# A change to a kernel

A Trainium2 kernel in raw Bass for eight cores. Each change is traced through the code before it is run; then its result is given, and at the end why.

## The inputs

From the reference program:

~~~python
D_MODEL = 1024
BATCH = 1
SEQ = 1024
DEPTH = 1
CHUNK = 64
Q_BLOCK = 128
HEAD_DIM = 64
N_SB_HEADS = 8
N_FOX_HEADS = 8
SB_WIDTH = N_SB_HEADS * HEAD_DIM
FOX_WIDTH = N_FOX_HEADS * HEAD_DIM
N_BRANCHES = 2
D_FF = 2816
CONV_WIDTH = 3
EPS = 1e-6
OFF_SB = 0
OFF_FOX = OFF_SB + 3 * SB_WIDTH
OFF_FORGET = OFF_FOX + 3 * FOX_WIDTH
OFF_GATE = OFF_FORGET + N_FOX_HEADS
IN_COLS = OFF_GATE + N_BRANCHES * D_MODEL
kernel_name = "hybrid_stickbreak_fox_convffn"
_drawn_inputs = setup_inputs
def setup_inputs(seed: int = 0) -> dict:
    key = jax.random.key(seed)
    ks = jax.random.split(key, 16)
    nrm = lambda k, shape, fan_in: jax.random.normal(k, shape, jnp.float32) * fan_in ** -0.5
    gain = lambda k, shape: 1.0 + 0.1 * jax.random.normal(k, shape, jnp.float32)
    return {
        "x": jax.random.normal(ks[0], (BATCH, SEQ, D_MODEL), jnp.float32),
        "g_mix": gain(ks[1], (DEPTH, D_MODEL)),
        "w_in": nrm(ks[2], (DEPTH, D_MODEL, IN_COLS), D_MODEL),
        "b_forget": jax.random.uniform(ks[3], (DEPTH, N_FOX_HEADS), jnp.float32, 1.0, 5.0),
        "b_gate": 0.01 * jax.random.normal(ks[4], (DEPTH, N_BRANCHES * D_MODEL), jnp.float32),
        "g_q": gain(ks[5], (DEPTH, HEAD_DIM)),
        "g_k": gain(ks[6], (DEPTH, HEAD_DIM)),
        "w_o_sb": nrm(ks[7], (DEPTH, SB_WIDTH, D_MODEL), SB_WIDTH),
        "w_o_fox": nrm(ks[8], (DEPTH, FOX_WIDTH, D_MODEL), FOX_WIDTH),
        "w_out": nrm(ks[9], (DEPTH, D_MODEL, D_MODEL), D_MODEL),
        "g_ffn": gain(ks[10], (DEPTH, D_MODEL)),
        "w_up": nrm(ks[11], (DEPTH, D_MODEL, 2 * D_FF), D_MODEL),
        "conv_w": nrm(ks[12], (DEPTH, CONV_WIDTH, 2 * D_FF), CONV_WIDTH),
        "conv_b": 0.01 * jax.random.normal(ks[13], (DEPTH, 2 * D_FF), jnp.float32),
        "w_down": nrm(ks[14], (DEPTH, D_FF, D_MODEL), D_FF),
    }
def setup_inputs(seed=0):
    import zlib
    import numpy as np
    out = dict(_drawn_inputs(seed))
    spreads = {}
    factors = {'b_gate': 25.936, 'g_q': 3.476, 'g_k': 3.37, 'conv_b': 8.0}
    for name, (base, spread) in spreads.items():
        noise = np.random.default_rng([zlib.crc32(name.encode()), seed]).standard_normal(out[name].shape)
        drawn = base * np.exp(spread * noise) if base else spread * noise
        out[name] = __import__('jax').numpy.asarray(drawn.astype(out[name].dtype))
    for name, factor in factors.items():
        out[name] = (out[name] * factor).astype(out[name].dtype)
    return out
~~~

## The kernel

This version passes the check below. Parts that the changes do not touch are left out, as marked.

~~~python
from contextlib import ExitStack
import concourse.bass as bass
from concourse import mybir
F32 = mybir.dt.float32
F32R = mybir.dt.float32r
ALU = mybir.AluOpType
ACT = mybir.ActivationFunctionType
NCORES = 8
P = 128
S = 1024
D = 1024
H = 8
# ... lines 13 to 16 left out
KT = D // P
TB = S // P
HALF = 512
# ... lines 20 to 23 left out
PAIRS = H // 2
W = 1024
RAWS, LATE_RAWS, RING = 6, 2, 3
WARM = 20
SB, FX = 0, 1
UNITS = 2 * (H + 1)
SB_HALO, FX_HALO = H, 2 * H + 1
# ... lines 31 to 38 left out
ORDER = [("v", SB, i) for i in range(4)]
# ... lines 40 to 54 left out
WIDX = {key: w for w, key in enumerate(ORDER)}
# ... lines 56 to 58 left out
ITEMS = []
for _i in range(4):
    ITEMS += [("x", 2 * _i), ("w", _i), ("x", 2 * _i + 1)]
ITEMS += [("w", w) for w in range(4, NW)]
ITEM_OF_W = {n: i for i, (kind, n) in enumerate(ITEMS) if kind == "w"}
ITEM_OF_X = {n: i for i, (kind, n) in enumerate(ITEMS) if kind == "x"}
def whole(w):
    return ORDER[w][0] in ("q", "gate", "branch", "out", "up")
SPLIT = [w for w in range(NW) if not whole(w)]
FIRST_DOWN = SPLIT.index(WIDX["down", 0])
def slot_of(w):
# ... lines 70 to 74 left out
        return ("ring", (FIRST_DOWN + late - RING - 2) % RING) if late < RING else ("x", late - RING)
    if RING <= n < RING + 2:
        return ("keys", n - RING)
# ... lines 78 to 90 stand in the diff
    if kind == "w" and whole(n):
        return None
    if kind == "x" or n < 4 or n >= WIDX["branch", 0] or ORDER[n] in (("k", 0), ("v", FX, 3)):
        return "vector"
    return "pool"
HIGH_COUNT = [sum(splitter(j) is not None for j in range(i + 1)) for i in range(len(ITEMS))]
LOW_COUNT = [sum(splitter(j) == splitter(i) for j in range(i + 1)) for i in range(len(ITEMS))]
def unit_index(a):
    return a if a < SB_HALO else a - 1
def build(nc, xt, wall, cols_in, mats_in, hmask_in, pad_in, out):
    cum_dram = nc.dram_tensor("neg_cum_forget", (H, S), F32, kind="Internal").ap()
    with ExitStack() as ctx:
# ... lines 103 to 106 left out
        def sem(name):
            return ctx.enter_context(nc.semaphore(name))
        raw = [sb(f"raw{j}", [P, W])[:] for j in range(RAWS)]
# ... lines 110 to 115 left out
        kk = sb("k_split", [P, 4, S], F32R)
# ... lines 117 to 126 left out
        stage_t = sb("stage", [P, KT * T])
        stage = [stage_t[:, HALF * c:HALF * c + HALF] for c in range(2)]
        o_t = sb("attn_out", [P, KT * T])
        o_full = o_t[:].rearrange("p (k t) -> p k t", k=KT)
        cum_t = sb("cum", [P, KT * T])
        cum = cum_t[:, 0:S]
# ... lines 133 to 137 left out
        halo_q = sb("halo_queries", [P, 2, HALO_AT + P], F32R)
# ... lines 139 to 150 left out
        gates_by = [t.rearrange("p (m b t) -> p m b t", m=n, b=2)[:, j] for t, n in (
            (prob_t[:, 3 * S - 6 * T:3 * S], 3), (qf_t[:], 2), (rms_t[:, 0:6 * T], 3)) for j in range(n)]
        gates = [gates_by[m // 2][:, m % 2, :] for m in range(2 * KT)]
        mix = cum_t[:].rearrange("p (k t) -> p k t", k=KT)
        h2 = rms_t[:].rearrange("p (k t) -> p k t", k=KT)
# ... lines 156 to 161 stand in the diff
        y_tmp = [stage_t[:, 2 * T * j:2 * T * (j + 1)].rearrange("p (b t) -> p b t", b=2) for j in range(4)]
        u_full = [stage_t[:, 4 * T + 2 * T * j:4 * T + 2 * T * (j + 1)].rearrange("p (c t) -> p c t", c=2) for j in range(2)]
        r2 = norm[:, 0:T]
# ... lines 165 to 168 left out
        pjb = [pj[:, 0:HALF], pj[:, HALF:]]
        tp, pv = tv[:, 0:HALF], tv[:, HALF:]
        turn_bank = [[t[:, 0:HALF], t[:, HALF:]] for t in sc]
        values_bank = [pv[:, 0:2 * P], pv[:, 2 * P:4 * P]]
        halo_ps = tp
        halo_low = [prob_t[:, 2 * S:2 * S + HALF], norm[:, 0:HALF]]
        halo_z = [cum_t[0:2 * H, 0:S], sc[FX_HALO % 2][0:2 * H, :]]
        v_bank = [pjb[0], pjb[1], sc[0][:, 0:HALF], sc[0][:, HALF:], sc[1][:, 0:HALF], sc[1][:, HALF:], tp, pjb[0]]
        q_bank = {SB: [sc[1][:, 0:HALF], sc[1][:, HALF:], tp, pjb[1]], FX: [pjb[0]] * PAIRS}
        trio = [t[:].rearrange("p (b n) -> p b n", b=2) for t in (pj, sc[0], sc[1])]
        out_bank = [trio[j][:, b, :] for j in (2, 0, 1) for b in range(2)]
        raw_in = [sem(f"raw_in{j}") for j in range(RAWS + LATE_RAWS)]
        w_high, low_v, low_g, w_used = sem("w_high"), sem("low_v"), sem("low_g"), sem("w_used")
        cols_sem, mats_sem, masks_sem, pad_sem = sem("cols_in"), sem("mats_in"), sem("masks_in"), sem("pad_in")
        ones_set, eps_set, gq_set = sem("ones_set"), sem("eps_set"), sem("gq_set")
        const_r, wf_high, wf_low = sem("const_r"), sem("wf_high"), sem("wf_low")
        squared, sq_added = sem("squared"), sem("sq_added")
        col_summed, row_summed, forget_done = sem("col_summed"), sem("row_summed"), sem("forget_done")
        col_ln, col_scale, row_ln, row_scale, own_scale = (sem(n) for n in ("col_ln", "col_scale", "row_ln", "row_scale", "own_sc"))
# ... lines 188 to 195 stand in the diff
        absd, expd, lned, summed, scanned, sb_w = (sem(n) for n in ("absd", "expd", "lned", "summed", "scanned", "sb_w"))
        fx_exp, inv_den, fx_w = sem("fx_exp"), sem("inv_den"), sem("fx_w")
        turned, pt_high, pt_low, pv_used = sem("turned"), sem("pt_high"), sem("pt_low"), sem("pv_used")
        half_out, o_sum, o_done = sem("half_out"), sem("o_sum"), sem("o_done")
        halo_q_set, halo_q_in, h_low, h_sum, h_masked = sem("halo_q_set"), sem("halo_q_in"), sem("h_low"), sem("h_sum"), sem("h_masked")
        hp_turned, hp_high, hp_low, hpv_done, hq_act, hq_dve, hq_picked, h_half, h_osum, h_odone = (sem(n) for n in (
            "hp_turned", "hp_high", "hp_low", "hpv_done", "hq_act", "hq_dve", "hq_picked", "h_half", "h_osum", "h_odone"))
        g_scaled, g_sig = sem("g_scaled"), sem("g_sig")
        y_mul, y_add = sem("y_mul"), sem("y_add")
        x_own_in, x2_done, x2_sq, ss_added, ss2, r2_ln, r2_done = (sem(n) for n in (
            "x_own_in", "x2_done", "x2_sq", "ss_added", "ss2", "r2_ln", "r2_done"))
        h2_done, u_normed = sem("h2_done"), sem("u_normed")
        u_tap2, u_tap1, u_conv, u_silu, a_full, a_high, a_low = (sem(n) for n in (
            "u_tap2", "u_tap1", "u_conv", "u_silu", "a_full", "a_high", "a_low"))
        half_done, out_copied, stored = sem("half_done"), [sem("out_copied0"), sem("out_copied1")], [sem("stored0"), sem("stored1")]
# ... lines 211 to 217 left out
        def low_done(i):
            return (low_g if splitter(i) == "pool" else low_v), LOW_COUNT[i]
        def split_ready(eng, w):
            eng.wait_ge(*low_done(ITEM_OF_W[w]))
        def prob(a):
            return prob_buf[2 if a == SB_HALO else a % 2]
# ... lines 224 to 230 left out
        def scores_of(a):
            return halo_z[(SB_HALO, FX_HALO).index(a)] if a in (SB_HALO, FX_HALO) else sc[a % 2][:]
        def halo_picked():
            return tp[:, 0:H * 33].rearrange("p (m e x) -> p m e x", e=2, x=33)[:, :, :, 0:32:8]
        def branch_of(a):
            return SB if a <= SB_HALO else FX
# ... lines 237 to 242 stand in the diff
        block = ctx.enter_context(nc.Block())
        @block.sync
        def _(sp):
            def load(i):
                j = RAW_PREV[i]
                if j is not None:
                    if splitter(j):
                        sp.wait_ge(*low_done(j))
                    else:
                        sp.wait_ge(w_used, ITEMS[j][1] + 1)
                    if ITEMS[j][0] == "x":
# ... lines 254 to 259 stand in the diff
            for i in range(3):
                load(i)
            sp.dma_start(mats[:], mats_in[:, 0:2, :]).then_inc(mats_sem, 16)
            sp.dma_start(stage_t[:, 0:2 * P].rearrange("p (a b) -> p a b", a=2), mats_in[:, 2:4, :]).then_inc(masks_sem, 16)
            sp.dma_start(hmask[:], hmask_in).then_inc(masks_sem, 16)
            sp.dma_start(o_t[0:H, 0:S], pad_in).then_inc(pad_sem, 16)
            for i in range(3, len(ITEMS)):
                if i == ITEM_OF_W[WIDX["k", 2]]:
                    sp.wait_ge(f_dve, 3)
                    sp.dma_start(cum_dram[:, :], cum[0:H, :]).then_inc(cum_stored, 16)
                if i == ITEM_OF_W[WIDX["out", 1]]:
                    sp.wait_ge(hq_picked, 2)
                    sp.dma_start(x_own, xt[:, :, OWN0:S].rearrange("k p t -> p k t")).then_inc(x_own_in, 16)
                load(i)
            sp.wait_ge(out_copied[1], 1)
            sp.dma_start(out[:, HALF:D], out_t[:, HALF:D]).then_inc(stored[1], 16)
            sp.wait_ge(stored[1], 16)
        @block.gpsimd
        def _(pool):
# ... lines 279 to 284 left out
            def halo_queries(p):
                pool.wait_ge(q_low, 3 if p >= PAIRS else 2 if p == PAIRS - 1 else 1)
                if p:
                    pool.wait_ge(halo_scored, p)
                else:
                    pool.wait_ge(halo_q_set, 1)
                for e in range(2):
                    at = halo_q[:, e, HALO_AT:HALO_AT + 64].rearrange("p (s k n) -> p s k n", s=2, n=8)[:, :, 0:HALO, 0]
                    o = pool.tensor_copy(at, qhl[:, p % PAIRS, e, :, 0:HALO].bitcast(F32))
                o.then_inc(halo_q_in, 1)
# ... lines 295 to 304 stand in the diff
        def _(pe):
            def plain(o, w, kts, moving, ready=None, first=0, last=KT - 1):
                i = ITEM_OF_W[w]
                pe.wait_ge(raw_in[RAW[i]], 16 * RAW_FILLS[i])
                for kt in kts:
                    if ready:
                        ready(kt)
                    mm = pe.matmul(o[:, 0:T], raw[RAW[i]][:, kt * P:(kt + 1) * P], moving[:, kt, :], start=kt == first, stop=kt == last)
# ... lines 313 to 318 left out
            def v_sb(t, kts):
                for kt in kts:
                    hi, lo = (a[:, HALF * (kt % 2):HALF * (kt % 2) + HALF] for a in parts(kt // 2))
                    mm = v_step(v_bank[t], t, kt, hi, lo, kt == 0, kt == KT - 1)
                    if t == TB - 1 and kt % 2 == 1:
                        mm.then_inc(w_used, 1)
# ... lines 325 to 331 left out
            def queries(br, p):
                w = WIDX["q", br, p]
                pe.wait_ge(own_scaled, KT)
                plain(q_bank[br][p], w, range(KT), x_scaled).then_inc(w_used, 1)
            def keys(p, c, kts):
                w = WIDX["k", p]
                split_ready(pe, w)
                hi, lo = (t.rearrange("p (k n) -> p k n", k=KT) for t in parts(w))
                for kt in kts:
                    xh, xl = (xhl[:, kt, s, HALF * c:HALF * c + HALF] for s in range(2))
                    pe.matmul(pjb[c], hi[:, kt, :], xh, start=kt == 0, stop=False)
                    pe.matmul(pjb[c], hi[:, kt, :], xl, start=False, stop=False)
                    mm = pe.matmul(pjb[c], lo[:, kt, :], xh, start=False, stop=kt == KT - 1)
                if kts[-1] == KT - 1:
                    mm.then_inc((k_half, w_used)[c], 1)
            def keys_norm(p, c):
                pe.wait_ge(k_sq, 2 * (p - PAIRS) + c + 1)
                if p == PAIRS:
                    pe.wait_ge(pt_high, 2 * H - 2)
                    pe.wait_ge(pt_low, 2 * H - 2)
                pe.matmul(norm_bank(p)[c], head_ones, norm[:, 0:HALF], start=True, stop=True).then_inc(k_norm, 1)
            def queries_norm():
                pe.wait_ge(q_sq, 1)
                pe.wait_ge(o_sum, 6)
                pe.wait_ge(h_sum, 1)
                pe.matmul(tp[:, 0:2 * T], head_ones, norm[:, 0:2 * T], start=True, stop=True)
# ... lines 358 to 365 stand in the diff
                if a >= 2:
                    pe.wait_ge(score_free, a - 1)
                    pe.wait_ge(pt_high, 2 * u - 2)
                    pe.wait_ge(pt_low, 2 * u - 2)
# ... lines 370 to 375 stand in the diff
                pe.matmul(o[:, S - P:S], identr[:], maskr[:, br, :], start=False, stop=True).then_inc(scored, 1)
            def score_halo(p):
                pe.wait_ge(halo_q_in, p + 1)
                if p == PAIRS:
                    pe.wait_ge(h_osum, 2)
                for a in heads_of(p):
                    h = unit_index(a) % H
                    for c in range(2):
                        at = HALO_AT - 64 * c - h
                        mm = pe.matmul(halo_ps, halo_q[:, h % 2, at:at + P], kk[:, k_slot(a), HALF * c:HALF * c + HALF],
                                       start=h == 0 and c == 0, stop=h == H - 1 and c == 1)
                mm.then_inc(halo_scored, 1)
# ... lines 388 to 391 left out
            def weights_ready(a):
                if branch_of(a) == SB:
                    pe.wait_ge(sb_w, a + 1)
                else:
                    pe.wait_ge(fx_w, a - SB_HALO)
# ... lines 397 to 402 left out
            def values(a):
# ... lines 404 to 408 left out
                for f in range(2):
                    pe.wait_ge(pt_high, 2 * u + f + 1)
                    pe.wait_ge(pt_low, 2 * u + f + 1)
# ... lines 412 to 436 left out
            def v_fx(n, kts=range(KT)):
# ... lines 438 to 441 left out
                elif n < 4:
                    pe.wait_ge(pt_high, 2 * H)
                    pe.wait_ge(pt_low, 2 * H)
# ... lines 445 to 448 left out
                for kt in kts:
# ... lines 450 to 453 left out
                    if t == TB - 1 and kt % 4 == 3:
                        mm.then_inc(w_used, 1)
                if t < TB - 1 and kts[-1] == KT - 1:
                    mm.then_inc(v_done, 1)
            def gate(m):
                w = WIDX["gate", m]
                if m < 9 and m % 3 != 1:
                    pe.wait_ge(k_ln, 2 * (m // 3 + 1) + 1 + GATE_BANK[m])
                else:
                    pe.wait_ge(g_scaled, max(n for n in range(m) if GATE_BANK[n] == GATE_BANK[m]) + 1)
                plain(pjb[GATE_BANK[m]], w, range(KT), x_scaled).then_inc(w_used, 1)
# ... lines 465 to 468 left out
            for part in range(3):
                if part == 1:
                    pe.wait_ge(*low_done(ITEM_OF_X[0]))
# ... lines 472 to 475 left out
            for kt in range(1, KT):
                pe.wait_ge(*low_done(ITEM_OF_X[kt]))
# ... lines 478 to 502 left out
            for p in range(PAIRS):
# ... lines 504 to 506 left out
                else:
                    pe.wait_ge(q_scaled, Q_AT[FX, p - 1] + 1)
                keys(p, 0, range(KT))
                if p == 0:
                    pe.wait_ge(f_summed, 2)
# ... lines 512 to 515 left out
                keys(p, 1, range(6))
                if p:
                    turn(a)
                keys(p, 1, range(6, KT))
                pe.wait_ge(k_staged, 2 * p + 1)
                queries(FX, p)
# ... lines 522 to 524 left out
                if p == 0:
                    pe.wait_ge(k_staged, 2)
                    queries(SB, PAIRS - 1)
# ... lines 528 to 535 stand in the diff
            pe.wait_ge(k_staged, 2 * PAIRS)
            keys(PAIRS, 1, range(6))
            turn(a)
            keys(PAIRS, 1, range(6, KT))
# ... lines 540 to 559 left out
            for p in range(PAIRS + 1, 2 * PAIRS):
# ... lines 561 to 566 left out
                keys(p, 0, range(KT))
                turn(a)
                if p == PAIRS + 1:
                    pe.wait_ge(v_low, 3 * TB)
                else:
# ... lines 572 to 584 stand in the diff
            gate(9)
            gate(10)
            turn(a)
            gate(11)
            values(a)
            turn(b)
            gate(12)
            values(b)
            gate(13)
            gate(14)
            halo_weigh(FX)
            gate(15)
            halo_values(FX)
            def branch(m, br):
                w = WIDX["branch", m]
                if m == 0:
                    pe.wait_ge(g_scaled, 2 * KT)
                elif m < 3:
                    pe.wait_ge(score_free, UNITS)
                    pe.wait_ge(pt_high, 4 * H)
                    pe.wait_ge(pt_low, 4 * H)
# ... lines 606 to 614 left out
            for m in range(KT):
                if m >= 3:
                    branch(m, SB)
                branch(m, FX).then_inc(w_used, 1)
# ... lines 619 to 629 left out
            for m in range(3):
                output(m, range(KT - 1, KT)).then_inc(w_used, 1)
            for m in range(3, KT):
                output(m, range(KT)).then_inc(w_used, 1)
# ... lines 634 to 637 left out
            def up(f, kts=range(KT)):
                for c in range(2):
# ... lines 640 to 649 left out
                    if kts[-1] == KT - 1:
                        mm.then_inc(w_used, 1)
            def down(f):
# ... lines 653 to 657 left out
                for c in range(2):
                    half = slice(HALF * c, HALF * c + HALF)
# ... lines 660 to 663 left out
                mm.then_inc(w_used, 1)
# ... lines 665 to 678 left out
        def _(act):
            high_at = [0]
            def square(i):
                w = ITEMS[i][1]
                act.activation(x_scaled[:, w, :], raw[RAW[i]][:, OWN0:S], ACT.Copy, scale=cols[:, CG_MIX + w:CG_MIX + w + 1]).then_inc(own_scaled, 1)
                if w >= 2:
                    act.wait_ge(sq_added, max(w - 2, 1))
                act.activation(prob_buf[w % 2], raw[RAW[i]], ACT.Square).then_inc(squared, 1)
            def high_to(n):
                for i in range(high_at[0], n):
# ... lines 689 to 692 left out
                    act.wait_ge(raw_in[RAW[i]], 16 * RAW_FILLS[i])
                    kind, w = ITEMS[i]
                    t = raw[RAW[i]]
                    if kind == "x":
                        act.activation(xhl[:, w, 0, :], t, ACT.Copy, scale=cols[:, CG_MIX + w:CG_MIX + w + 1]).then_inc(w_high, 1)
                    else:
                        if PREV[w] is not None:
                            act.wait_ge(w_used, PREV[w] + 1)
                        elif slot_of(w)[0] == "x":
                            act.wait_ge(w_used, WIDX["branch", 0])
                        act.activation(parts(w)[0], t, ACT.Copy).then_inc(w_high, 1)
# ... lines 704 to 708 left out
            def v_out(br, n):
                hh, t = divmod(n, TB)
                if br == SB:
                    if t < TB - 1:
                        act.wait_ge(v_done, t + 1)
                    else:
                        act.wait_ge(w_used, 4)
# ... lines 716 to 720 left out
                else:
                    act.wait_ge(w_used, WIDX["v", FX, 2 * hh] + 2)
# ... lines 723 to 725 left out
            def q_out(group):
# ... lines 727 to 732 left out
                for e, src in enumerate((slice(0, HD), slice(HD, P))):
                    for dst in (slice(0, HD), slice(HD, P)):
                        a = act.activation(qhl[dst, first:end, e, 0, :], qf[src, first:end, :], ACT.Copy)
                a.then_inc(q_high, 1)
            def k_out(p, c):
                if p < PAIRS:
                    act.wait_ge(k_staged, 2 * p + c + 1)
                else:
                    act.wait_ge(k_normed, 2 * (p - PAIRS) + c + 1)
                if p >= 2:
# ... lines 743 to 750 stand in the diff
                act.wait_ge(q_normed, 1)
                if n:
                    act.wait_ge(k_normed, n)
                act.activation(norm[:, 0:HALF], stage[c], ACT.Square).then_inc(k_sq, 1)
            def k_inverse(p, c):
                n = 2 * (p - PAIRS) + c
                act.wait_ge(k_norm, n + 1)
                act.activation(norm[:, 0:HALF], norm_bank(p)[c], ACT.Ln, scale=1.0 / HD, bias=eps).then_inc(k_ln, 1)
                act.wait_ge(k_ln, n + 1)
                act.activation(norm[:, 0:HALF], norm[:, 0:HALF], ACT.Exp, scale=-0.5).then_inc(k_inv, 1)
            def sb_exp(a):
                rows = slice(0, 2 * H if a == SB_HALO else P)
                if a == SB_HALO:
# ... lines 764 to 771 left out
            def sb_ln(a):
                rows = slice(0, 2 * H if a == SB_HALO else P)
                act.wait_ge(expd, a + 1)
                act.activation(prob(a)[rows, :], prob(a)[rows, :], ACT.Ln, bias=1.0).then_inc(lned, 1)
            def sb_end(a):
                rows = slice(0, 2 * H if a == SB_HALO else P)
                act.wait_ge(score_free, a + 1)
                act.activation(prob(a)[rows, :], prob(a)[rows, :], ACT.Exp).then_inc(sb_w, 1)
# ... lines 780 to 789 stand in the diff
                x = a - SB_HALO - 1
                rows = slice(0, 2 * H if a == FX_HALO else P)
# ... lines 792 to 799 stand in the diff
                    act.wait_ge(turned, k + 1)
                    if k >= 2:
                        act.wait_ge(pv_used, k - 1)
                    act.activation(pt[:, f, :, 0, :], turn_bank[a % 2][f].rearrange("p (k t) -> p k t", k=4), ACT.Copy).then_inc(pt_high, 1)
            def half_sum(a):
                u = unit_index(a)
                own, other = rows_of(a)
# ... lines 807 to 809 left out
                act.activation(otmp[own, :], values_bank[u % 2][other, :], ACT.Copy).then_inc(half_out, 1)
# ... lines 811 to 817 left out
            def halo_weights(br):
# ... lines 819 to 822 left out
                act.activation(pth[:, :, 0, :], tph, ACT.Copy).then_inc(hp_high, 1)
            def halo_copy(br):
                act.wait_ge(hpv_done, 2 * br + 1)
                act.activation(prob((SB_HALO, FX_HALO)[br])[0:4 * H, 0:HALF], tp[0:4 * H, :], ACT.Copy).then_inc(hq_act, 1)
            def halo_out(br):
# ... lines 828 to 832 left out
                act.activation(otmp_h[HD:P, :, :], pvh[0:HD, :, 1, :], ACT.Copy).then_inc(h_half, 1)
# ... lines 834 to 837 left out
            act.activation(wf[:, :, 0:4, :], wf_full, ACT.Copy).then_inc(wf_high, 1)
            high_to(13)
            act.wait_ge(col_summed, 1)
            act.activation(rcol, pv[:, 0:TB], ACT.Ln, scale=1.0 / D, bias=eps).then_inc(col_ln, 1)
# ... lines 842 to 848 left out
            act.activation(rms, sc[0][:], ACT.Ln, scale=1.0 / D, bias=eps).then_inc(row_ln, 1)
# ... lines 850 to 852 left out
            for c in range(2):
                act.wait_ge(forget_done, c + 1)
                act.activation(prob_buf[2][0:H, HALF * c:HALF * c + HALF], (pv, pjb[1])[c][4 * H:5 * H, :], ACT.Copy).then_inc(f_crossed, 1)
            act.wait_ge(f_scaled, 2)
            act.activation(prob_buf[2][0:H, :], prob_buf[2][0:H, :], ACT.Identity, bias=cols[0:H, C_BF:C_BF + 1]).then_inc(f_act, 1)
            act.wait_ge(f_act, 1)
            act.activation(cum[0:H, :], prob_buf[2][0:H, :], ACT.Abs).then_inc(f_act, 1)
            act.wait_ge(f_act, 2)
            act.activation(cum[0:H, :], cum[0:H, :], ACT.Exp, scale=-1.0).then_inc(f_act, 1)
            q_out(0)
            act.wait_ge(f_act, 3)
            act.activation(cum[0:H, :], cum[0:H, :], ACT.Ln, bias=1.0).then_inc(f_act, 1)
# ... lines 865 to 898 left out
            sb_ln(SB_HALO)
            sb_end(b)
            act.wait_ge(q_norm, 1)
            act.activation(norm[:, 0:2 * T], tp[:, 0:2 * T], ACT.Ln, scale=1.0 / HD, bias=eps)
            act.activation(norm[:, 2 * T:4 * T], pv[:, 0:2 * T], ACT.Ln, scale=1.0 / HD, bias=eps).then_inc(q_ln, 1)
# ... lines 904 to 906 left out
            turn_out(b)
            high_through("v", FX, 2)
            sb_end(SB_HALO)
            half_sum(b)
            k_square(PAIRS, 0)
            halo_weights(SB)
# ... lines 913 to 918 stand in the diff
            k_inverse(PAIRS, 1)
            k_out(PAIRS, 1)
            for n in range(2 * TB):
                if n == 2:
                    halo_out(SB)
                if n in (10, 13):
                    fx_weights(heads_of(PAIRS)[n // 13])
                v_out(FX, n)
                if n in (5, 8):
                    high_through(*(("v", FX, 3), ("k", PAIRS + 1))[n // 8])
            for p in range(PAIRS + 1, 2 * PAIRS):
                a, b = heads_of(p - 1)
                if p > PAIRS + 1:
                    fx_weights(a)
                if p > PAIRS + 1:
                    fx_weights(b)
                k_square(p, 0)
                turn_out(a)
                k_inverse(p, 0)
                k_out(p, 0)
                half_sum(a)
                k_square(p, 1)
                turn_out(b)
                k_inverse(p, 1)
                half_sum(b)
                k_out(p, 1)
                if p + 1 < 2 * PAIRS:
                    high_through("k", p + 1)
# ... lines 947 to 955 stand in the diff
            act.preload_act_table_set("sigmoid_and_others")
            half_sum(b)
            def sigmoid(m):
                n = CB_GATE + KT * (m % 2) + m // 2
                act.wait_ge(g_scaled, m + 1)
                act.activation(gates[m], gates[m], ACT.Sigmoid, bias=cols[:, n:n + 1]).then_inc(g_sig, 1)
            halo_weights(FX)
            for m in range(6):
                sigmoid(m)
            halo_copy(FX)
            for m in range(6, 12):
                sigmoid(m)
            halo_out(FX)
# ... lines 969 to 971 left out
            def channels_out(m):
                act.wait_ge(x2_done, m + 1)
                act.activation(h2[:, m, :], x2[:, m, :], ACT.Copy, scale=cols[:, CG_FFN + m:CG_FFN + m + 1]).then_inc(h2_done, 1)
# ... lines 975 to 980 left out
            act.activation(r2, out_bank[0][:, 0:T], ACT.Ln, scale=1.0 / D, bias=eps).then_inc(r2_ln, 1)
            act.wait_ge(r2_ln, 1)
            act.activation(r2, r2, ACT.Exp, scale=-0.5).then_inc(r2_done, 1)
            def conv_start(f):
# ... lines 985 to 987 left out
                for c in range(2):
                    n = c * FT + f
                    act.activation(u_conv_t[f % 2][:, c, :], u_full[f % 2][:, c, HALO:T], ACT.Identity,
                                   scale=cols[:, C_TAP[2] + n:C_TAP[2] + n + 1], bias=cols[:, C_CONV_B + n:C_CONV_B + n + 1]).then_inc(u_tap2, 1)
# ... lines 992 to 994 left out
            def act_out(f):
                act.wait_ge(a_full, f + 1)
                act.activation(act_t[:, f, 0, :], act_full[f % 2], ACT.Copy).then_inc(a_high, 1)
# ... lines 998 to 1012 left out
            act.activation(out_t[:, 0:HALF], tv[:, 0:HALF], ACT.Copy).then_inc(out_copied[0], 1)
            act.wait_ge(out_copied[0], 1)
            act.dma_start(out[:, 0:HALF], out_t[:, 0:HALF]).then_inc(stored[0], 16)
            act.wait_ge(stored[0], 16)
        @block.vector
        def _(dve):
            low_at = [0]
            def low_to(n):
                for i in range(low_at[0], n):
# ... lines 1022 to 1026 left out
                    if kind == "x":
                        dve.scalar_tensor_tensor(out=xhl[:, w, 1, :], in0=t, scalar=cols[:, CG_MIX + w:CG_MIX + w + 1],
                                                 in1=xhl[:, w, 0, :].bitcast(F32), op0=ALU.mult, op1=ALU.subtract).then_inc(low_v, 1)
                    else:
                        hi, lo = parts(w)
                        dve.tensor_tensor(lo, t, hi.bitcast(F32), ALU.subtract).then_inc(low_v, 1)
# ... lines 1033 to 1035 left out
            def v_out(br, n):
# ... lines 1037 to 1039 left out
                dve.wait_ge(v_high, n + 1 + (TB if br == FX else 0))
                dve.scalar_tensor_tensor(out=v[:, t, h, 1, :], in0=src.rearrange("p (h d) -> p h d", d=HD), scalar=rcol[:, t:t + 1],
                                         in1=v[:, t, h, 0, :].bitcast(F32), op0=ALU.mult, op1=ALU.subtract).then_inc(v_low, 1)
            def q_full(br, p):
                dve.wait_ge(w_used, WIDX["q", br, p] + 1)
# ... lines 1045 to 1048 left out
            def q_out(group):
                _, first, end = Q_GROUPS[group]
                dve.wait_ge(q_high, group + 1)
                for e, src in enumerate((slice(0, HD), slice(HD, P))):
                    for dst in (slice(0, HD), slice(HD, P)):
                        d = dve.tensor_tensor(qhl[dst, first:end, e, 1, :], qf[src, first:end, :], qhl[src, first:end, e, 0, :].bitcast(F32),
                                              ALU.subtract)
                d.then_inc(q_low, 1)
            def k_full(p, c):
                if c:
                    dve.wait_ge(w_used, WIDX["k", p] + 1)
                else:
                    dve.wait_ge(k_half, p + 1)
                dve.tensor_tensor(stage[c], pjb[c], rms[:, HALF * c:HALF * c + HALF], ALU.mult).then_inc(k_staged, 1)
            def k_normal(p, c):
                n = 2 * (p - PAIRS) + c + 1
                dve.wait_ge(k_inv, n)
# ... lines 1066 to 1077 stand in the diff
                dve.wait_ge(lned, a + 1)
                dve.scalar_tensor_tensor(out=pr, in0=s, scalar=0.0, in1=pr, op0=ALU.max, op1=ALU.add).then_inc(summed, 1)
                dve.wait_ge(summed, a + 1)
                dve.tensor_tensor_scan(pr[:, ::-1], pr[:, ::-1], pr[:, ::-1], 0.0, ALU.add, ALU.bypass).then_inc(scanned, 1)
            def sb_log(a):
                rows = slice(0, 2 * H if a == SB_HALO else P)
                pr = prob(a)[rows, :]
                dve.wait_ge(scanned, a + 1)
                dve.tensor_tensor(pr, scores_of(a), pr, ALU.subtract).then_inc(score_free, 1)
            def fx_bias(a):
                x = a - SB_HALO - 1
                rows = slice(0, 2 * H if a == FX_HALO else P)
                if a == FX_HALO:
                    dve.wait_ge(h_masked, 2)
                    dve.wait_ge(cum_halo_in, 16 * HALO)
# ... lines 1093 to 1100 stand in the diff
            def fx_weights(a):
                x = a - SB_HALO - 1
                rows = slice(0, 2 * H if a == FX_HALO else P)
                dve.wait_ge(fx_exp, x + 1)
# ... lines 1105 to 1112 stand in the diff
            def head_out(a):
                u = unit_index(a)
                own = rows_of(a)[0]
                dve.wait_ge(half_out, u + 1)
                dve.tensor_tensor(otmp[own, :], values_bank[u % 2][own, :], otmp[own, :], ALU.add).then_inc(o_sum, 1)
                dve.wait_ge(o_sum, u + 1)
                dve.tensor_tensor(o_full[own, u // 2, HALO:T], otmp[own, 0:P], otmp[own, P:2 * P], ALU.add).then_inc(o_done, 1)
            def halo_sum(br):
# ... lines 1121 to 1126 stand in the diff
                    rows = slice(64 * c, 64 * c + 2 * H)
                    d = dve.tensor_tensor(halo_z[br][:, HALF * c:HALF * c + HALF], halo_ps[rows, :], halo_low[br][rows, :], ALU.add)
                d.then_inc(h_sum, 1)
            def halo_mask(br):
                s = halo_z[br][:, OWN0:S]
# ... lines 1132 to 1135 left out
            def halo_weights(br):
                dve.wait_ge(hp_high, br + 1)
                tph = tp[:, 0:TB * 2 * H].rearrange("p (t r) -> p t r", t=TB)
                dve.tensor_tensor(pth[:, :, 1, :], tph, pth[:, :, 0, :].bitcast(F32), ALU.subtract).then_inc(hp_low, 1)
            def halo_copy(br):
                dve.wait_ge(hpv_done, 2 * br + 2)
                dve.tensor_copy(prob((SB_HALO, FX_HALO)[br])[0:4 * H, HALF:S], pv[0:4 * H, :]).then_inc(hq_dve, 1)
# ... lines 1143 to 1149 left out
            def gate(m):
                dve.wait_ge(w_used, WIDX["gate", m] + 1)
                if m == 0:
                    dve.wait_ge(hq_picked, 1)
                dve.tensor_tensor(gates[m], pjb[GATE_BANK[m]][:, 0:T], rown[:], ALU.mult).then_inc(g_scaled, 1)
# ... lines 1155 to 1159 left out
            dve.tensor_tensor(wf[:, :, 4, :], wf_full[:, :, 0, :], wf[:, :, 0, :].bitcast(F32), ALU.subtract).then_inc(wf_low, 1)
            def square_add(kt):
# ... lines 1162 to 1164 left out
                other = prob_buf[0] if kt == 1 else prob_buf[2]
                dve.tensor_tensor(prob_buf[2], other, prob_buf[kt % 2], ALU.add).then_inc(sq_added, 1)
# ... lines 1167 to 1174 left out
            dve.tensor_copy(rown[:], rms[:, OWN0:S]).then_inc(own_scale, 1)
# ... lines 1176 to 1178 left out
            for c in range(2):
                dve.wait_ge(f_crossed, c + 1)
                logits = prob_buf[2][0:H, HALF * c:HALF * c + HALF]
                dve.tensor_tensor(logits, (pv, pjb[1])[c][0:H, :], logits, ALU.add).then_inc(f_summed, 1)
                dve.wait_ge(f_summed, c + 1)
                dve.tensor_tensor(logits, logits, rms[0:H, HALF * c:HALF * c + HALF], ALU.mult).then_inc(f_scaled, 1)
            q_full(SB, 1)
            q_full(SB, 2)
            dve.wait_ge(f_act, 2)
            dve.tensor_scalar(prob_buf[2][0:H, :], prob_buf[2][0:H, :], 0.0, None, ALU.min).then_inc(f_dve, 1)
# ... lines 1189 to 1195 left out
            dve.wait_ge(f_act, 4)
            dve.wait_ge(f_dve, 1)
            dve.tensor_tensor_scan(cum[0:H, :], cum[0:H, :], prob_buf[2][0:H, :], 0.0, ALU.add, ALU.subtract).then_inc(f_dve, 1)
            dve.wait_ge(f_dve, 2)
            dve.wait_ge(pad_sem, 16)
            dve.tensor_tensor(cum[0:H, :], cum[0:H, :], o_t[0:H, 0:S], ALU.add).then_inc(f_dve, 1)
# ... lines 1202 to 1244 left out
            k_out(PAIRS, 1)
            a, b = heads_of(PAIRS)
            for n in range(2 * TB):
                if n == 2:
                    halo_out(SB)
                if n in (9, 12):
                    fx_bias((a, b)[n // 12])
                if n in (11, 14):
                    fx_weights((a, b)[n // 14])
                v_out(FX, n)
                if n == 5:
                    low_through("v", FX, 3)
            for p in range(PAIRS + 1, 2 * PAIRS):
                a, b = heads_of(p - 1)
# ... lines 1259 to 1298 stand in the diff
            gate(15)
            halo_copy(FX)
            halo_out(FX)
            for m in range(KT):
                t = y_tmp[m % 4]
                dve.wait_ge(w_used, WIDX["branch", m] + 1)
# ... lines 1305 to 1315 left out
            for m in range(KT):
                dve.wait_ge(w_used, WIDX["out", m] + 1)
# ... lines 1318 to 1328 left out
            def act_low(f):
                dve.wait_ge(a_high, f + 1)
                dve.tensor_tensor(act_t[:, f, 1, :], act_full[f % 2], act_t[:, f, 0, :].bitcast(F32), ALU.subtract).then_inc(a_low, 1)
            def tail_items(f):
                return min(ITEM_OF_W[WIDX["up", 1, f]] + TAIL_LEAD, len(ITEMS))
            for f in range(FT):
                s, u = u_full[f % 2], u_conv_t[f % 2]
                dve.wait_ge(w_used, WIDX["up", 1, f] + 1)
# ... lines 1337 to 1354 left out
            dve.wait_ge(w_used, NW)
            dve.tensor_copy(out_t[:, HALF:D], tv[:, HALF:]).then_inc(out_copied[1], 1)
def kernel(x, g_mix, w_in, b_forget, b_gate, g_q, g_k, w_o_sb, w_o_fox, w_out, g_ffn, w_up, conv_w, conv_b, w_down):
# ... lines 1358 to 1412 left out
    def given(name, shape):
        return nc.dram_tensor(name, shape, F32, kind="ExternalInput").ap()
# ... lines 1415 to 1428 left out
~~~

## The check

Each version is built for the chip and then run in the instruction-level simulator with its race detector on. The run must end, and the outputs must be finite and agree with the reference within bounds. A version can fail by a data race, a semaphore race, a deadlock, NaN or inf, wrong values, a read of memory that it has not written, or a refusal by the build. The simulator fills memory that was never written with NaN and refuses most reads of bytes that still belong to an earlier tile.

## Change 1, to the kernel above

~~~diff
--- before.py
+++ after.py
@@ -78,13 +78,19 @@
     return ("ring", n if n < RING else (n - RING - 2) % RING)
 PREV = [max([u for u in range(w) if slot_of(u) and slot_of(u) == slot_of(w)], default=None) for w in range(NW)]
 LATE_ITEM = [ITEM_OF_W[WIDX["out", RAWS]], ITEM_OF_W[WIDX["up", 0, 0]] + RAWS + 1]
+LOAN_ITEM, LOAN_END = ITEM_OF_W[WIDX["v", FX, 0]], ITEM_OF_W[WIDX["gate", 14]]
 RAW, _free = [], list(range(RAWS))
 for _i in range(len(ITEMS)):
+    if _i == LOAN_ITEM:
+        LOAN = _free.pop(0)
+    if _i == LOAN_END:
+        _free.insert(0, LOAN)
     if _i in LATE_ITEM:
         _free.insert(0, RAWS + LATE_ITEM.index(_i))
     RAW.append(_free.pop(0))
     _free.append(RAW[-1])
 RAW_PREV = [max([j for j in range(i) if RAW[j] == RAW[i]], default=None) for i in range(len(ITEMS))]
+LOAN_PREV = max(j for j in range(LOAN_ITEM) if RAW[j] == LOAN)
 RAW_FILLS = [sum(RAW[j] == RAW[i] for j in range(i + 1)) for i in range(len(ITEMS))]
 def splitter(i):
     kind, n = ITEMS[i]
@@ -156,6 +162,7 @@
         sq2 = [norm[:, T * j:T * j + T] for j in range(1, 4)]
         cum_halo = stage_t[0:2 * H, 0:S]
         act_t = v_t[:, 0:FT * 2 * P].rearrange("p (f s t) -> p f s t", f=FT, s=2)
+        cum_buf = [raw[LOAN], cum]
         raw += [o_t[:, 0:W], cum_t[:, 0:W]]
         x_own = prob_t[:, 0:KT * T].rearrange("p (k t) -> p k t", k=KT)
         x2 = prob_t[:, KT * T:2 * KT * T].rearrange("p (k t) -> p k t", k=KT)
@@ -188,8 +195,9 @@
         v_done, v_high, v_low = sem("v_done"), sem("v_high"), sem("v_low")
         own_scaled, q_scaled, q_high, q_low = (sem(n) for n in ("own_scaled", "q_scaled", "q_high", "q_low"))
         q_sq, q_norm, q_ln, q_inv, q_normed = (sem(n) for n in ("q_sq", "q_norm", "q_ln", "q_inv", "q_normed"))
-        f_crossed, f_summed, f_scaled, f_act, f_dve, cum_stored, cum_in, cum_halo_in = (sem(n) for n in (
-            "f_crossed", "f_summed", "f_scaled", "f_act", "f_dve", "cum_stored", "cum_in", "cum_halo_in"))
+        f_crossed, f_summed, f_scaled, f_act, f_dve, cum_stored, cum_halo_in = (sem(n) for n in (
+            "f_crossed", "f_summed", "f_scaled", "f_act", "f_dve", "cum_stored", "cum_halo_in"))
+        cum_in = [sem("cum_in0"), sem("cum_in1")]
         k_half, k_staged, k_sq, k_norm, k_ln, k_inv, k_normed, k_high, k_low = (sem(n) for n in (
             "k_half", "k_staged", "k_sq", "k_norm", "k_ln", "k_inv", "k_normed", "k_high", "k_low"))
         scored, halo_scored, score_free = sem("scored"), sem("halo_scored"), sem("score_free")
@@ -237,6 +245,9 @@
         def k_slot(a):
             u = unit_index(a)
             return 2 * (u // 2 % 2) + u % 2
+        def k_split_at(a, c):
+            u = unit_index(a)
+            return 4 * (u // 2) + 2 * c + u % 2 + 1
         def rows_of(a):
             lo, hi = slice(0, HD), slice(HD, P)
             return (lo, hi) if unit_index(a) % 2 == 0 else (hi, lo)
@@ -254,6 +265,8 @@
                         sp.wait_ge(squared, ITEMS[j][1] + 1)
                 elif i >= RAWS:
                     sp.wait_ge(w_used, WIDX["out", 0] if RAW[i] == RAWS else WIDX["up", 0, 0])
+                if i == LOAN_END:
+                    sp.wait_ge(score_free, SB_HALO + H)
                 kind, n = ITEMS[i]
                 sp.dma_start(raw[RAW[i]], xt[n] if kind == "x" else wall[n]).then_inc(raw_in[RAW[i]], 16)
             sp.dma_start(cols[:], cols_in).then_inc(cols_sem, 16)
@@ -295,10 +308,12 @@
             for i, (kind, w) in enumerate(ITEMS):
                 if splitter(i) == "pool":
                     hi, lo = parts(w)
-                    if ORDER[w][0] == "k" and ORDER[w][1] != PAIRS:
+                    if ORDER[w][0] == "k" and ORDER[w][1] > PAIRS:
                         halo_queries(ORDER[w][1] - 1)
                     pool.wait_ge(w_high, HIGH_COUNT[i])
                     pool.tensor_tensor(lo, raw[RAW[i]], hi.bitcast(F32), ALU.subtract).then_inc(low_g, 1)
+                    if ORDER[w][0] == "k" and ORDER[w][1] < PAIRS:
+                        halo_queries(ORDER[w][1] - 1)
                     if ORDER[w] in (("k", PAIRS - 1), ("k", 2 * PAIRS - 1)):
                         halo_queries(ORDER[w][1])
         @block.tensor
@@ -358,8 +373,6 @@
                 pe.matmul(pv[:, 0:2 * T], head_ones, norm[:, 2 * T:4 * T], start=True, stop=True).then_inc(q_norm, 1)
             def score(a):
                 u, br = unit_index(a), branch_of(a)
-                pe.wait_ge(k_high, u - u % 2 + 2)
-                pe.wait_ge(k_low, u - u % 2 + 2)
                 group = 3 if br == FX else 2 if u == 2 * PAIRS - 2 or u == 2 * PAIRS - 1 else 1
                 pe.wait_ge(q_high, group)
                 pe.wait_ge(q_low, group)
@@ -370,6 +383,8 @@
                 o = sc[a % 2]
                 m, e = u % H // 2, u % 2
                 for c in range(2):
+                    pe.wait_ge(k_high, k_split_at(a, c))
+                    pe.wait_ge(k_low, k_split_at(a, c))
                     keys_c = kk[:, k_slot(a), HALF * c:HALF * c + HALF]
                     pe.matmul(o[:, HALF * c:HALF * c + HALF], qhl[:, m, e, 0, HALO:T], keys_c, start=True, stop=False)
                     pe.matmul(o[:, HALF * c:HALF * c + HALF], qhl[:, m, e, 1, HALO:T], keys_c, start=False, stop=c == 0)
@@ -528,8 +543,9 @@
                 for n, u in enumerate(heads_of(p)):
                     score(u)
                     if p and not n:
+                        score_halo(p - 1)
                         values(b)
-                score_halo(p)
+            score_halo(PAIRS - 1)
             a, b = heads_of(PAIRS - 1)
             pe.wait_ge(q_scaled, 2 * PAIRS)
             keys(PAIRS, 0, range(KT))
@@ -572,13 +588,14 @@
                     pe.wait_ge(g_scaled, g)
                 keys(p, 1, range(4))
                 keys_norm(p, 0)
+                keys(p, 1, range(4, 6))
                 values(a)
-                keys(p, 1, range(4, KT))
+                keys(p, 1, range(6, KT))
                 turn(b)
                 gate(g)
                 keys_norm(p, 1)
+                gate(g + 1)
                 values(b)
-                gate(g + 1)
                 gate(g + 2)
                 score_pair(p)
             a, b = heads_of(2 * PAIRS - 1)
@@ -743,8 +760,7 @@
                     act.wait_ge(halo_scored, p - 1)
                 for a in heads_of(p):
                     r = rows_of(a)[0]
-                    o = act.activation(kk[r, k_slot(a), HALF * c:HALF * c + HALF], stage[c][r, :], ACT.Copy)
-                o.then_inc(k_high, 1)
+                    act.activation(kk[r, k_slot(a), HALF * c:HALF * c + HALF], stage[c][r, :], ACT.Copy).then_inc(k_high, 1)
             def k_square(p, c):
                 n = 2 * (p - PAIRS) + c
                 act.wait_ge(k_staged, 2 * p + c + 1)
@@ -780,10 +796,15 @@
             def load_cum(x):
                 act.wait_ge(cum_stored, 16)
                 if x < H:
-                    act.wait_ge(score_free, SB_HALO + 1 + x)
-                    act.dma_start(cum, cum_dram[x:x + 1, :].to_broadcast([P, S])).then_inc(cum_in, 16)
-                else:
-                    act.wait_ge(k_low, 4 * PAIRS)
+                    if x:
+                        act.wait_ge(score_free, SB_HALO + x)
+                    elif splitter(LOAN_PREV):
+                        act.wait_ge(*low_done(LOAN_PREV))
+                    else:
+                        act.wait_ge(w_used, ITEMS[LOAN_PREV][1] + 1)
+                    act.dma_start(cum_buf[x % 2], cum_dram[x:x + 1, :].to_broadcast([P, S])).then_inc(cum_in[x % 2], 16)
+                else:
+                    act.wait_ge(k_low, 8 * PAIRS)
                     for k in range(HALO):
                         act.dma_start(cum_halo[H * k:H * k + H, :], cum_dram[:, :]).then_inc(cum_halo_in, 16)
             def fx_weights(a):
@@ -792,8 +813,8 @@
                 act.wait_ge(score_free, a + 1)
                 act.activation(prob(a)[rows, :], prob(a)[rows, :], ACT.Exp, scale=-1.0, bias=row_max[rows, x:x + 1],
                                accum_out=den[rows, x:x + 1]).then_inc(fx_exp, 1)
-                if x + 1 < H:
-                    load_cum(x + 1)
+                if x + 2 < H:
+                    load_cum(x + 2)
             def turn_out(a):
                 for f in range(2):
                     k = 2 * unit_index(a) + f
@@ -913,6 +934,7 @@
             k_inverse(PAIRS, 0)
             q_out(2)
             load_cum(0)
+            load_cum(1)
             k_out(PAIRS, 0)
             k_square(PAIRS, 1)
             halo_copy(SB)
@@ -947,9 +969,9 @@
             a, b = heads_of(2 * PAIRS - 1)
             load_cum(H)
             fx_weights(a)
+            fx_weights(b)
+            turn_out(a)
             halo_lows(FX)
-            turn_out(a)
-            fx_weights(b)
             half_sum(a)
             turn_out(b)
             fx_weights(FX_HALO)
@@ -1066,12 +1088,12 @@
                 dve.scalar_tensor_tensor(out=stage[c], in0=stage[c], scalar=cols[:, C_GK:C_GK + 1], in1=norm[:, 0:HALF],
                                          op0=ALU.mult, op1=ALU.mult).then_inc(k_normed, 1)
             def k_out(p, c):
-                dve.wait_ge(k_high, 2 * p + c + 1)
                 for a in heads_of(p):
                     own, other = rows_of(a)
                     half = slice(HALF * c, HALF * c + HALF)
-                    d = dve.tensor_tensor(kk[other, k_slot(a), half], stage[c][own, :], kk[own, k_slot(a), half].bitcast(F32), ALU.subtract)
-                d.then_inc(k_low, 1)
+                    dve.wait_ge(k_high, k_split_at(a, c))
+                    dve.tensor_tensor(kk[other, k_slot(a), half], stage[c][own, :], kk[own, k_slot(a), half].bitcast(F32),
+                                      ALU.subtract).then_inc(k_low, 1)
             def sb_sum(a):
                 rows = slice(0, 2 * H if a == SB_HALO else P)
                 pr, s = prob(a)[rows, :], scores_of(a)
@@ -1093,8 +1115,8 @@
                     bias = cum_halo
                 else:
                     dve.wait_ge(scored, unit_index(a) + 1)
-                    dve.wait_ge(cum_in, 16 * (x + 1))
-                    bias = cum
+                    dve.wait_ge(cum_in[x % 2], 16 * (x // 2 + 1))
+                    bias = cum_buf[x % 2]
                 dve.wait_ge(turned, 2 * unit_index(a - 2 if a != SB_HALO + 2 else a - 4) + 2)
                 dve.tensor_tensor_reduce(out=prob(a)[rows, :], in0=scores_of(a), in1=bias[rows, :], scale=-1.0, scalar=3.0e38,
                                          op0=ALU.add, op1=ALU.min, accum_out=row_max[rows, x:x + 1]).then_inc(score_free, 1)
@@ -1105,8 +1127,8 @@
                 dve.reciprocal(rden[rows, x:x + 1], den[rows, x:x + 1]).then_inc(inv_den, 1)
                 dve.wait_ge(inv_den, x + 1)
                 dve.tensor_scalar(prob(a)[rows, :], prob(a)[rows, :], rden[rows, x:x + 1], None, ALU.mult).then_inc(fx_w, 1)
-            def turn_out(a):
-                for f in range(2):
+            def turn_out(a, halves=range(2)):
+                for f in halves:
                     dve.wait_ge(pt_high, 2 * unit_index(a) + f + 1)
                     dve.tensor_tensor(pt[:, f, :, 1, :], turn_bank[a % 2][f].rearrange("p (k t) -> p k t", k=4), pt[:, f, :, 0, :].bitcast(F32),
                                       ALU.subtract).then_inc(pt_low, 1)
@@ -1121,6 +1143,7 @@
                 dve.wait_ge(h_low, br + 1)
                 if br:
                     dve.wait_ge(pt_high, 4 * H - 2)
+                    dve.wait_ge(pt_low, 4 * H - 2)
                 else:
                     dve.wait_ge(cum_stored, 16)
                 for c in range(2):
@@ -1259,40 +1282,40 @@
                 g = 3 * (p - PAIRS - 1)
                 if p > PAIRS + 1:
                     fx_bias(a)
+                    fx_bias(b)
                     fx_weights(a)
-                    fx_bias(b)
+                    fx_weights(b)
                 k_full(p, 0)
-                if p > PAIRS + 1:
-                    fx_weights(b)
                 turn_out(a)
                 k_normal(p, 0)
                 k_out(p, 0)
                 k_full(p, 1)
                 head_out(a)
-                turn_out(b)
+                turn_out(b, [0])
                 gate(g)
+                turn_out(b, [1])
                 k_normal(p, 1)
+                gate(g + 1)
+                k_out(p, 1)
                 head_out(b)
-                k_out(p, 1)
-                gate(g + 1)
                 gate(g + 2)
             a, b = heads_of(2 * PAIRS - 1)
             fx_bias(a)
+            fx_bias(b)
             fx_weights(a)
             gate(9)
-            fx_bias(b)
+            fx_weights(b)
             turn_out(a)
             gate(10)
-            fx_weights(b)
-            head_out(a)
             halo_sum(FX)
             halo_mask(FX)
+            head_out(a)
+            turn_out(b)
+            gate(11)
             fx_bias(FX_HALO)
-            gate(11)
-            turn_out(b)
+            head_out(b)
+            gate(12)
             fx_weights(FX_HALO)
-            gate(12)
-            head_out(b)
             gate(13)
             halo_weights(FX)
             gate(14)
~~~

### Trace

1. Hunks in order.
- Schedule: `LOAN` leaves the raw ring from item `("v", FX, 0)` to `("gate", 14)`; `LOAN_PREV` is that buffer's last item before.
- `cum_buf = [raw[LOAN], cum]`; `cum_in` becomes two semaphores.
- `k_split_at`; SP adds a `score_free` wait at `LOAN_END`.
- Pool: for k below PAIRS the halo queries follow the split.
- PE: `score` waits per half; `score_halo(p-1)` moves into the next pair; keys/gate/values reordered.
- ACT: `k_out` increments per head; `load_cum` has two buffers; the tail is reordered.
- DVE: `k_out` per head; `fx_bias` uses two buffers; `turn_out` takes halves; `halo_sum` adds a `pt_low` wait; loop and tail reordered.

2. Split counts. Each `(p, c)` now adds two to `k_high` and two to `k_low`. `4 * (u // 2) + 2 * c + u % 2 + 1` gives for p=0: c=0 → 1, 2; c=1 → 3, 4. For p=7: 29, 30, 31, 32. The total is 32 = `8 * PAIRS`, the value in `load_cum(H)`. ACT and DVE walk c then head in that order on their strict FIFO queues. The numbers agree.

3. Does DVE overwrite `stage[c]` in a later `k_full` while ACT still copies from it? DVE `k_out` waits for the second head's count, 4p+2c+2, before ending, so both ACT copies of that half are complete. `load_cum(H)` writes `cum_halo` in stage only after `k_low` 32, which follows every reader.

4. Does PE read a key half early? `score(u)` waits both counts for each half before its matmuls. `score_halo(p-1)` reads both heads and halves of the old pair; `score(2p-1)` had already waited for 4(p-1)+4. Closed.

5. Are old keys overwritten before the delayed halo scores? `k_slot` alternates by pair, so pair p reuses pair p-2. ACT `k_out(p)` waits `halo_scored, p - 1`, meaning `score_halo(p-2)` done; that is issued in iteration p-1, before `keys(p)`. DVE's low rows follow `k_high`, hence the same wait. For p=4 it needs 3, from iteration 3. No cycle.

6. Pool and PE. After splitting k(1), `halo_queries(0)` waits `halo_q_set`. After k(2), query 1 waits `halo_scored` 1, from iteration 1, which needs only k(1) and query 0. After k(3), query 2 waits 2, query 3 waits 3; the third comes after `score(6)`, which needs k(3), already split. `score_halo(3)` follows the loop. Every wait names earlier work. Had the split remained behind the query, k(2) would wait on iteration 1, still finite. Pool reaches k(4) later than before, but its keys are used only after the loop. Exact ACT positions in lines 865 to 898 are left out; nothing printed closes a cycle.

7. The loaned buffer's first write. `load_cum(0)` waits `cum_stored` and either `low_done(LOAN_PREV)` or `w_used` of it. The low split follows the high split, so both raw readers are covered; a whole weight is covered by PE's count. The buffer is P by 1024 floats and `cum` is S=1024 wide, so shapes agree. `cum_buf` is formed before `raw +=` and LOAN is one of 0 to 5.

8. Reuse of the two cum buffers. `fx_bias` x raises `score_free` to SB_HALO+x+2. `load_cum(y)` waits SB_HALO+y, exactly `fx_bias` y-2: y=2 waits 10, x=0 gives 10; y=7 waits 15, x=5 gives 15. For y=1 the wait is 9, the end of `sb_log(SB_HALO)`, the last printed reader of `halo_z[0]`, which lies in `cum_t`. Semaphore waits are 16, 32, 48, 64 per buffer. The next fill begins only after the previous wait was passed, so no two DMAs in flight share a semaphore, the hazard in the Trainium skill's "DMA: Bandwidth & Descriptors".

9. Return of the loan. `load(gate 14)` has `RAW_PREV` = LOAN_PREV and adds `score_free >= SB_HALO + 8`. The last even x is 6, which gives 8+8=16. This equals the wait. Can SP block something that `fx_bias` 6 needs? `scored` for that head comes from `score_pair(7)`, after gate(8); the weights through there precede gate 14, since `w_used` counts follow weight order. Gates 15 onward wait behind it harmlessly.

10. FX loop, p=6. DVE: bias a, bias b, weights a, weights b. Bias b (x=3) needs `load_cum(3)`, issued in ACT's `fx_weights` x=1, earlier. `prob` a and b are different buffers and their old turns are waited for through `turned`. ACT's `load_cum(4)` needs bias x=2, already awaited by that same function.

11. The new middle of that iteration. PE: turn(b), gate(3), keys_norm(1), gate(4), values(b), gate(5). The `gate` waits fit norm results in the two pj halves: gate(3) and gate(5) wait `k_ln`, gate(4) waits a previous `g_scaled`. DVE runs gate(3) before `turn_out(b, [1])`, which precedes values(b). ACT `k_out(p,1)` comes after `half_sum(b)`, which needs values(b), which needs gate(4) on PE and both `pt_low` halves. DVE reaches `k_out(p,1)` only after those, then `head_out(b)`. `half_sum(b)` needs no `head_out(b)`; no printed cycle.

12. The `pt` halves: ACT waits `pv_used` before refilling, and DVE waits `pt_high` per half; splitting the calls preserves order and count.

13. Tail. Units 15 and 16 use sc[1] and sc[0]; FX_HALO=17 uses sc[1]. `halo_sum(FX)` writes sc[1] after `pt_high` 30 and the added `pt_low` 30, both completing turn 15. ACT's turn_out(b) and PE turn(b) use sc[0], so they collide with no access to sc[1]. The Trainium skill's "PSUM — Partial Sum Buffer" makes even two engines' reads of one bank and one quadrant at once a collision; on tp, the two engines' reads are ordered anyway: ACT's `halo_lows` ends with `h_low`, which DVE awaits.

14. Tail liveness. PE turn(a) needs gate(10) issued, whose bank wait needs at most DVE gate(9), before `turn_out(a)`. values(a) needs gate(11), at most DVE gate(10). `head_out(a)` gets `half_sum(a)`, after `halo_lows`. PE gate(12) needs at most DVE gate(11), which stands before `head_out(b)`. ACT's `fx_weights(FX_HALO)` needs the halo bias, also before `head_out(b)`. `halo_weigh` then gets `fx_w` 9. It drains.

15. The riskiest new access is the cum load into a raw buffer; `low_done`/`w_used` on LOAN_PREV closes its start and `score_free` 16 its end. The semaphore counts and queue orders printed agree, with only unseen lines as residual risk. The forecast is a pass.

Verdict before the run: it passes the check (chance of passing: 83 in 100).

### Result

The version passed the check. It also gave the right result on a Trainium2 chip.

## Why change 1 passed

A near version failed with a data race:

~~~text
RaceCondition: Single-core race (core 0)
WRITE(scores1) without proper synchronization with prior op READ(scores1) which is DVE instruction #267, but this WRITE is only synchronized with DVE instructions through #265.
Prior Instruction I-4860 : DVE TensorTensor wait:S[pt_high]>=29 out=[dt.float32r@prob_turned_set+128:[[2080, 128], [256, 4], [1, 128]]] in=[dt.float32@scores1_set:[[1024, 128], [1, 512]], dt.float32@prob_turned_set:[[2080, 128], [256, 4], [1, 128]]] op=AluOpType.subtract  update:S[pt_low]++1
[cut]
~~~

From that version to this one:

~~~diff
--- before.py
+++ after.py
@@ -1144,4 +1144,5 @@
                 if br:
                     dve.wait_ge(pt_high, 4 * H - 2)
+                    dve.wait_ge(pt_low, 4 * H - 2)
                 else:
                     dve.wait_ge(cum_stored, 16)
~~~

The place easiest to break is `halo_sum(FX)`, which writes `halo_z[1]`. `FX_HALO` is 17, so that lies in `sc[1]`. Head 15 (unit 14) is turned in the same banks, and DVE's `turn_out(a)` reads them as pt_low counts 29 and 30.

Before the change, `head_out(a)` stood ahead of `halo_sum(FX)`. Its `half_out` wait reached back through ACT's `half_sum(a)` to PE's `values(a)`, which waits for `pt_low` 29 and 30, so both reads were known finished. The change moves `head_out(a)` behind the halo sum, and it also moves `fx_weights(b)`, whose own wait on `inv_den` came after those reads, ahead of `turn_out(a)`; together this loses the proof. `dve.wait_ge(pt_low, 4 * H - 2)` waits for 30 and restores it.

The near version lacks only this line. Its prior read is I-4860, a DVE subtract waiting `pt_high` 29 (2·14+1), reading 512 columns of scores1. The writing instruction is cut from the message, but the one added line stands directly before the adds in `halo_sum`, and the add for c=0 writes those same 512 columns; this write was ordered only through DVE #265, not #267. `pt_high` 30 counts ACT copies and says nothing of DVE's reads.

The message supplies the deciding rule: the detector does not take DVE queue order as completion. The Trainium skill's VectorE page calls a same-engine read-after-write unsafe.

The trace in hindsight. The forecast was right. Step 13 decided it: it found `sc[1]` and the added `pt_low` 30, though it did not name the moved `head_out(a)` and `fx_weights(b)` that together made the wait necessary. Step 15 ranked the cum load as riskiest; the near run shows the halo write failing instead.

The counts hold on recount: 32 splits, `score_free` 10, 15 and 16, gates 3 to 5, `fx_w` 9.

Step 6 left open ACT's order in omitted lines, and step 13 relied on the omitted `halo_lows` for `h_low`; the passing run shows no deadlock or race there in the simulator, and the chip run gave the right result.

To carry over. When a reorder moves an instruction whose wait indirectly proved earlier DVE reads in a PSUM bank complete, check that the DVE write to the same columns, now issued first, still follows a wait that proves those reads complete, such as one on the readers' own semaphore, or an explicit drain. A count from another engine's copies of the same data does not prove it, unless those copies themselves followed a wait that proves the reads complete.
